# A change to a kernel

A Trainium2 kernel in raw Bass. Each change is traced through the code before it is run; then its result is given, and at the end why.

## The inputs

From the reference program:

~~~python
D_MODEL = 2048
BATCH = 1
SEQ = 256
DEPTH = 2
MIX_WIDTH = D_MODEL
MLSTM_WIDTH = MIX_WIDTH // 2
MLSTM_HEADS = 4
MLSTM_DV = MLSTM_WIDTH // MLSTM_HEADS
MLSTM_DK = MLSTM_DV // 2
MLSTM_CHUNK = 64
POOL_WIDTH = MIX_WIDTH - MLSTM_WIDTH
POOL_WINDOWS = (2, 4, 8, 16)
POOL_GROUP = POOL_WIDTH // len(POOL_WINDOWS)
EVEN_SIZES = (MLSTM_HEADS * MLSTM_DK, MLSTM_HEADS * MLSTM_DK, MLSTM_WIDTH, MLSTM_WIDTH, MLSTM_HEADS, MLSTM_HEADS, POOL_WIDTH)
EVEN_IN = sum(EVEN_SIZES)
GLA_HEADS = 4
GLA_DK_TOTAL = D_MODEL // 2
GLA_DV_TOTAL = D_MODEL
GLA_DK = GLA_DK_TOTAL // GLA_HEADS
GLA_DV = GLA_DV_TOTAL // GLA_HEADS
GLA_GATE_RANK = 16
GLA_TAU = 16.0
GLA_CHUNK = 32
ODD_SIZES = (GLA_DK_TOTAL, GLA_DK_TOTAL, GLA_DV_TOTAL, GLA_DV_TOTAL, GLA_GATE_RANK)
ODD_IN = sum(ODD_SIZES)
PEER_KEYS = 128
PEER_EXPERTS = PEER_KEYS * PEER_KEYS
PEER_HEADS = 8
PEER_QDIM = 256
PEER_HALF = PEER_QDIM // 2
PEER_TOPK = 16
PEER_BLOCK = 128
N_EVEN = (DEPTH + 1) // 2
N_ODD = DEPTH // 2
def setup_inputs(seed: int = 0) -> dict:
    key = jax.random.key(seed)
    ks = jax.random.split(key, 21)
    f32 = jnp.float32
    def nrm(k, shape, std):
        return jax.random.normal(k, shape, f32) * std
    def gain(k, shape):
        return 1.0 + 0.02 * jax.random.normal(k, shape, f32)
    return {
        'x': jax.random.normal(ks[0], (BATCH, SEQ, D_MODEL), f32),
        'e_norm': gain(ks[1], (N_EVEN, D_MODEL)),
        'e_w_in': nrm(ks[2], (N_EVEN, D_MODEL, EVEN_IN), D_MODEL ** -0.5),
        'e_b_igate': nrm(ks[3], (N_EVEN, MLSTM_HEADS), 0.1),
        'e_b_fgate': 3.0 + nrm(ks[4], (N_EVEN, MLSTM_HEADS), 0.5),
        'e_head_gain': gain(ks[5], (N_EVEN, MLSTM_WIDTH)),
        'e_w_pool': nrm(ks[6], (N_EVEN, len(POOL_WINDOWS), POOL_GROUP, POOL_GROUP), POOL_GROUP ** -0.5),
        'e_pool_scale': gain(ks[7], (N_EVEN, POOL_WIDTH)),
        'e_w_out': nrm(ks[8], (N_EVEN, MIX_WIDTH, D_MODEL), MIX_WIDTH ** -0.5),
        'o_norm': gain(ks[9], (N_ODD, D_MODEL)),
        'o_w_in': nrm(ks[10], (N_ODD, D_MODEL, ODD_IN), D_MODEL ** -0.5),
        'o_w_gate': nrm(ks[11], (N_ODD, GLA_GATE_RANK, GLA_DK_TOTAL), GLA_GATE_RANK ** -0.5),
        'o_b_gate': nrm(ks[12], (N_ODD, GLA_DK_TOTAL), 0.1),
        'o_head_gain': gain(ks[13], (N_ODD, GLA_DV_TOTAL)),
        'o_w_out': nrm(ks[14], (N_ODD, GLA_DV_TOTAL, D_MODEL), GLA_DV_TOTAL ** -0.5),
        'f_norm': gain(ks[15], (DEPTH, D_MODEL)),
        'f_w_q': nrm(ks[16], (DEPTH, D_MODEL, PEER_HEADS * PEER_QDIM), D_MODEL ** -0.5),
        'f_sub_keys': nrm(ks[17], (DEPTH, PEER_HEADS, 2, PEER_KEYS, PEER_HALF), PEER_HALF ** -0.5),
        'f_u': nrm(ks[18], (DEPTH, PEER_EXPERTS, D_MODEL), D_MODEL ** -0.5),
        'f_v': nrm(ks[19], (DEPTH, PEER_EXPERTS, D_MODEL), PEER_HEADS ** -0.5),
        'final_norm': gain(ks[20], (D_MODEL,)),
    }
def setup_inputs(seed=0):
    import zlib
    import numpy as np
    out = dict(_drawn_inputs(seed))
    spreads = {}
    factors = {'e_b_igate': 200.0, 'o_head_gain': 28.488, 'final_norm': 23.652}
    for name, (base, spread) in spreads.items():
        noise = np.random.default_rng([zlib.crc32(name.encode()), seed]).standard_normal(out[name].shape)
        drawn = base * np.exp(spread * noise) if base else spread * noise
        out[name] = jnp.asarray(drawn.astype(out[name].dtype))
    for name, factor in factors.items():
        out[name] = (out[name] * factor).astype(out[name].dtype)
    return out
~~~

## The kernel

This version passes the check below. Parts that the changes do not touch are left out, as marked.

~~~python
from contextlib import ExitStack
import concourse.bass as bass
import numpy as np
from concourse import mybir
F32 = mybir.dt.float32
F32R = mybir.dt.float32r
BF16 = mybir.dt.bfloat16
U32 = mybir.dt.uint32
ALU = mybir.AluOpType
ACT = mybir.ActivationFunctionType
AX = mybir.AxisListType
P = 128
D = 2048
T = 256
TB = T // P
KB = D // P
# ... lines 17 to 23 left out
G_TAU = 16.0
G_SUB = 16
N_KEYS = 128
# ... lines 27 to 43 stand in the diff
          ("qk", 1, 32), ("r", 1, 32), ("v", 1, 32), ("out", 1, 32), ("wq", 1, 32),
          ("u", 1, 256), ("vt", 1, 256)]
SLAB0, _n = {}, 0
for _name, _layer, _k in PHASES:
    SLAB0[_name, _layer] = _n
    _n += _k
# ... lines 50 to 56 stand in the diff
E_Q, E_K, E_V, E_SO = 8192, 9216, 10240, 12288
E_PAD, E_PW = 16, 16 + T
E_PT, E_S2, E_S4 = 14336, 16512, 18688
# ... lines 60 to 66 left out
def decoder_kernel(nc, x_in, dense0, dense1, u0, u1, v_tab, keys, gains, last_gain, gates_in, w_pool, inv_count,
                   w_glow, w_gate, out):
    ctx = ExitStack()
    with ctx:
        def sb(name, shape, dt=F32):
            return ctx.enter_context(nc.sbuf_tensor(name, shape, dt))
        def S(name):
            return ctx.enter_context(nc.semaphore(name))
        spill = nc.dram_tensor("x_spill", (P, TB * D), F32).ap()
        big = sb("big", [P, 32768])
        act_hi_t = sb("act_hi_t", [P, KB, T], F32R)
        act_lo_t = sb("act_lo_t", [P, KB, T], F32R)
# ... lines 79 to 81 left out
        w_hi = sb("w_hi", [P, RING, SLAB], F32R)
# ... lines 83 to 85 left out
        iota = sb("iota", [P, TOPK])
        iota2 = sb("iota2", [P, P, 2], BF16)
        ident = sb("ident", [P, P])
        zrow = sb("zrow", [1, P])
        epst = sb("epst", [P, 1])
        credit = sb("credit", [1, 2])
        tri01 = sb("tri01", [P, T])
# ... lines 93 to 107 stand in the diff
        ps = ctx.enter_context(nc.psum_tensor("ps", [P, 8, 512], F32))
        s_x = [S(f"s_x{c}") for c in range(4)]
        s_landed = [S(f"s_landed{s}") for s in range(RING)]
# ... lines 111 to 117 left out
        s_lo = S("s_lo")
        s_used = S("s_used")
        s_evac = S("s_evac")
# ... lines 121 to 136 left out
        s_tk = S("s_tk")
# ... lines 138 to 175 left out
        s_sc = S("s_sc")
        s_cvs = S("s_cvs")
        s_cexp = S("s_cexp")
        s_slots = S("s_slots")
        s_jt_ps = S("s_jt_ps")
        s_jt = S("s_jt")
        s_key1 = S("s_key1")
# ... lines 183 to 188 stand in the diff
        def at(o, n, k=None):
            a = big[:, o:o + n]
            return a if k is None else a.rearrange("p (k t) -> p k t", k=k)
        def pool_bank(j):
            return ps[:, (5, 6, 7, 2)[j // 2], T * (j % 2):T * (j % 2) + T]
# ... lines 194 to 201 left out
            return at(O_V + 1024 * (g % KE_BUFS), 1024, 8)
        G_PER = P // G_SUB
        def exp_count(g):
# ... lines 205 to 212 stand in the diff
        def banks(b, nb):
            return ps[:, b:b + nb, :].rearrange("p b n -> p (b n)")
        G_NORM = [0, 16, 32, 48]
# ... lines 216 to 237 left out
        def _(sp):
            for c in range(4):
                sp.dma_start(at(XT + 1024 * c, 1024), x_in[:, c // 2, 1024 * (c % 2):1024 * (c % 2 + 1)]).then_inc(s_x[c], 16)
            sp.dma_start(gain[:, :], gains).then_inc(s_gain, 16)
            def load(slot, n, src, wait=True):
                if wait:
                    sp.wait_ge(s_used, n - (RING - 1))
                sp.dma_start(w_raw[:, slot, :], src).then_inc(s_landed[slot], 16)
            for layer, (dense, u) in enumerate(((dense0, u0), (dense1, u1))):
                n0 = SLAB0["qk", layer]
                if layer == 0:
                    for s in range(RING):
                        load(s, s, dense[s], wait=False)
                with sp.Fori(1 if layer == 0 else 0, DENSE[layer] // RING) as i:
                    for s in range(RING):
                        load(s, i * RING + (n0 + s), dense[bass.ds(i * RING + s, 1)].rearrange("a p n -> (a p) n"))
                n0 = SLAB0["u", layer]
                with sp.Fori(0, 2 * N_KEYS // RING) as i:
                    for s in range(RING):
# ... lines 257 to 271 stand in the diff
                        sp.wait_ge(s_fin_act, c + 1)
                    else:
                        sp.wait_ge(s_fin, 4 * tb + c + 1 - 2 * tb)
                    sp.dma_start(out[:, tb, 512 * c:512 * (c + 1)], at(F_OUT + D * tb + 512 * c, 512)).then_inc(s_out, 16)
            sp.wait_ge(s_out, 128)
        @block.gpsimd
        def _(pool):
# ... lines 279 to 291 left out
            pool.dma_start(wg[:, :, 0:4], gates_in[:, 0:KB, 0:4]).then_inc(s_consts, 16)
# ... lines 293 to 344 left out
            def exponents():
# ... lines 346 to 349 left out
                pool.tensor_tensor(at(O_QE, 2048).rearrange("p (g t) -> p g t", t=G_SUB), b3,
                                   b3[:, :, mid:mid + 1].broadcast_to([P, 128, G_SUB]), ALU.subtract).then_inc(s_karg, 1)
                for g in range(T // G_SUB):
                    s0, n = g // G_PER * P, G_SUB * (g % G_PER + 1)
                    ref = G_SUB * g + mid
                    if g == 2:
                        for o, t in ((O_QX, P), (O_KX, 0)):
                            pool.tensor_tensor(at(o, 1024, 8), b8[:, :, t:t + P],
                                               b8[:, :, P - 1:P].broadcast_to([P, 8, P]), ALU.subtract).then_inc(s_karg, 1)
                    if g >= KE_BUFS:
                        pool.wait_ge(s_att_ps, att_count(g - KE_BUFS))
                    pool.tensor_tensor(ke_buf(g)[:, :, 0:n], b8[:, :, s0:s0 + n],
                                       b8[:, :, ref:ref + 1].broadcast_to([P, 8, n]), ALU.subtract).then_inc(s_karg, 1)
            for layer in range(2):
                if layer == 1:
                    whole(FILL["h", 1])
                    exponents()
                pool.wait_ge(s_xadd, rows_added(2 * layer + 1, 8))
                for c in range(PIECES):
# ... lines 369 to 379 stand in the diff
                    pool.dma_start(at(O_WGL, 256), w_glow).then_inc(s_consts, 16)
                    pool.dma_start(big[0:G_RANK, O_WGATE:O_WGATE + 1024], w_gate).then_inc(s_consts, 16)
                    pool.dma_start(at(K_KEYS, 2048), keys[1]).then_inc(s_keys, 16)
        @block.scalar
        def _(act):
# ... lines 385 to 390 left out
            def hi(slot, n):
                act.wait_ge(s_landed[slot], (n // RING + 1) * 16 if isinstance(n, int) else (n - slot) * 4 + 16)
                act.activation(w_hi[:, slot, :], w_raw[:, slot, :], ACT.Copy).then_inc(s_hi, 1)
# ... lines 394 to 397 left out
            def ahead(n0):
                hi(0, n0)
                hi(1, n0 + 1)
                flush()
                hi(2, n0 + 2)
                hi(3, n0 + 3)
            def stream(name, layer, nblocks, evac, after=None):
                n0 = SLAB0[name, layer]
                evac(0)
                if after:
                    after(-1)
                def turn(i):
                    hi(0, i * 4 + n0)
                    hi(1, i * 4 + (n0 + 1))
                    evac(i * 2 - 1)
                    if after:
                        after(i * 2 - 2)
                    hi(2, i * 4 + (n0 + 2))
                    hi(3, i * 4 + (n0 + 3))
                    evac(i * 2)
                    if after:
                        after(i * 2 - 1)
                with act.Fori(1, nblocks // 2) as i:
                    turn(i)
                def last():
                    evac(nblocks - 1)
                    if after:
                        after(nblocks - 2)
                        after(nblocks - 1)
                pending[0] = last
            def block_to(name, layer, o, func=ACT.Copy, width=T, skip=0, scale=1.0, hi_part=None):
                n0 = SLAB0[name, layer]
                turnwise = [0]
                def evac(b):
                    if isinstance(b, int):
                        par = b % 2
                        dst = at(o + skip + b * width, T)
                    else:
                        par = 1 - turnwise[0] % 2
                        turnwise[0] += 1
                        dst = big[:, bass.ds(b * width + (o + skip), T)]
# ... lines 439 to 637 left out
            def experts(layer):
                norm(2 * layer + 1, SLAB0["wq", layer])
                qbase = SLAB0["wq", layer]
                sc = at(K_SC, 4096).rearrange("p (b h c n) -> p b h c n", b=TB, h=HEADS, c=2)
                q_turn = [0]
                def q_evac(b):
                    if isinstance(b, int):
                        par = b % 2
                    else:
                        par = 1 - q_turn[0] % 2
# ... lines 648 to 653 left out
                def sc_save(q):
                    if isinstance(q, int):
                        if q < 0:
                            return
                        par, head = q % 2, q // 2
                        act.wait_ge(s_sc_ps, 16 * layer + q + 2)
                        act.activation(sc[:, :, head, par, :], bank(2 + par, T, TB), ACT.Copy).then_inc(s_sc, 1)
                    else:
                        par = s_turn[0] % 2
# ... lines 663 to 665 left out
                        dst = src.rearrange("p (a n) -> p a n", n=P)[:, 0:17:16, :]
                        act.activation(dst, bank(2 + par, T, TB), ACT.Copy).then_inc(s_sc, 1)
                stream("wq", layer, 16, q_evac, after=sc_save)
                ahead(SLAB0["u", layer])
                ubase = SLAB0["u", layer]
                def ge(b, par, first=False):
                    act.wait_ge(s_used, b * 2 + (ubase + 2))
                    dst = at(b * T, T) if isinstance(b, int) else big[:, bass.ds(b * T, T)]
                    act.activation(dst, bank(par, T), ACT.Gelu).then_inc(s_evac, 1)
                act.wait_ge(s_spill, 16 * PIECES * (layer + 1))
                ge(0, 0)
                for s in range(4):
                    hi(s, ubase + 4 + s)
                    if s % 2:
                        ge(s // 2 + 1, (s // 2 + 1) % 2)
                def u_turn(i):
                    for s in range(8):
# ... lines 683 to 721 stand in the diff
            experts(1)
            deviations(4)
            act.wait_ge(s_diag, TB * 4 + 2)
# ... lines 725 to 729 left out
        def _(dve):
# ... lines 731 to 735 left out
            def lo(slot, n):
                dve.wait_ge(s_hi, n + 1)
                dve.tensor_tensor(w_lo[:, slot, :], w_raw[:, slot, :], w_hi[:, slot, :].bitcast(F32),
                                  ALU.subtract).then_inc(s_lo, 1)
            def ahead(n0):
                for s in range(RING):
                    lo(s, n0 + s)
            def stream(name, layer, nslabs):
                n0 = SLAB0[name, layer]
                with dve.Fori(1, nslabs // RING) as i:
                    for s in range(RING):
                        lo(s, i * RING + (n0 + s))
# ... lines 748 to 988 left out
            tk_count = [0]
# ... lines 990 to 993 left out
            def topk_steps(i):
# ... lines 995 to 1022 left out
                if isinstance(i, int):
                    de, dc = e12[:, :, i, :], cv[:, i, :]
                else:
                    de = e12[:, :, bass.ds(i, 1), :].rearrange("p c a k -> p c (a k)")
                    dc = cv[:, bass.ds(i, 1), :].rearrange("p a k -> p (a k)")
                yield lambda: tk_chain(dve.tensor_reduce(de, pick.rearrange("p (c k j) -> p c k j", c=2, j=TOPK), AX.X, ALU.add))
# ... lines 1029 to 1064 stand in the diff
                pairs = rstd[:, :].rearrange("p (t x) -> p t x", x=2)
                for c in range(WPARTS):
# ... lines 1067 to 1159 stand in the diff
                    tb, c = BY_BANK[n]
                    if c < 2:
                        dve.wait_ge(s_used, vbase + 2 * N_KEYS - RING)
                    elif n < 7:
                        dve.wait_ge(s_ypart, 4 * layer + 1 + (n - 4) + 1)
                    else:
                        dve.wait_ge(s_used, vbase + 2 * N_KEYS)
# ... lines 1167 to 1170 left out
                if layer == 1:
                    dve.wait_ge(s_last_gain, 16)
                    dve.wait_ge(s_xadd, rows_added(k, 4))
                    for c in range(2):
                        dve.tensor_tensor(at(F_SCALED + 512 * c, 512), xs(1, c), at(F_GAIN + 512 * c, 512),
                                          ALU.mult).then_inc(s_scaled, 1)
# ... lines 1177 to 1202 left out
        def _(pe):
# ... lines 1204 to 1207 left out
            def half_block(slot, n, b, half, fill=None):
                pe.wait_ge(s_lo, n + 1)
                for k in range(8):
                    kb = 8 * half + k
                    if fill is not None:
                        pe.wait_ge(s_alo, KB * fill + max(kb, 3) + 1)
                    c = slice(P * k, P * (k + 1))
                    ins = three(ps[:, b, 0:T], w_hi[:, slot, c], w_lo[:, slot, c], act_hi_t[:, kb, :],
                                act_lo_t[:, kb, :], start=kb == 0, stop=kb == KB - 1)
                ins.then_inc(s_used, 1)
# ... lines 1218 to 1240 left out
            def v_groups(layer, ngroups):
                n0 = SLAB0["v", layer]
                for g in range(ngroups):
                    if g >= 2:
                        pe.wait_ge(s_vevac, 4 * layer + 2 * (g - 1))
                    for q in range(8):
# ... lines 1247 to 1257 left out
                        ins.then_inc(s_used, 1)
            def turn(k):
                for tb in range(TB):
                    pe.wait_ge(s_diag, TB * k + tb + 1)
# ... lines 1262 to 1264 left out
            def out_gemm(layer, beside):
                n0 = SLAB0["out", layer]
                def piece(g, q, tb):
                    for k in range(2):
                        kb = 2 * q + k
                        if g == 0 and tb == 0:
                            pe.wait_ge(s_alo, KB * FILL["y", layer] + kb + 1)
                        c = slice(512 * k, 512 * (k + 1))
                        t = slice(P * tb, P * (tb + 1))
                        o = bank(OUT_BANKS[layer][g % 2][tb])
                        pe.matmul(o, act_lo_t[:, kb, t], w_hi[:, q % 4, c], start=kb == 0, stop=False)
                        pe.matmul(o, act_hi_t[:, kb, t], w_lo[:, q % 4, c], start=False, stop=False)
                        ins = pe.matmul(o, act_hi_t[:, kb, t], w_hi[:, q % 4, c], start=False, stop=kb == KB - 1)
                    return ins
# ... lines 1279 to 1295 stand in the diff
                turn(0)
                gemm("qk", 0, 8, fill=FILL["h", 0])
                pe.wait_ge(s_pool, POOL_CONSTS)
# ... lines 1299 to 1307 left out
                def scores(h):
                    if h == 0:
                        pe.wait_ge(s_rows, 1)
                        pe.wait_ge(s_vevac, 4)
                        pe.wait_ge(s_evac, BLOCK0["p", 0])
# ... lines 1313 to 1325 left out
                def outputs(h):
# ... lines 1327 to 1332 left out
                    for vt in range(2):
                        v = [at(E_V + 1024 * sb_ + 256 * h + P * vt, P) for sb_ in range(2)]
                        pe.matmul(ps[:, 7, T * vt:T * vt + T], v[0], w[:, 0:T], start=True, stop=True)
                        pe.matmul(ps[:, 7, T * vt + P:T * vt + T], v[1], w[:, T:384], start=False, stop=False,
                                  skip_group_check=True)
# ... lines 1338 to 1357 left out
                def blocks(name, beside):
# ... lines 1359 to 1371 left out
            def odd():
# ... lines 1373 to 1426 left out
                def o_head(h):
# ... lines 1428 to 1431 left out
                    for vt in range(4):
# ... lines 1433 to 1436 left out
                        ins = pe.matmul(ps[:, b, o + P:o + T], v[1], w[1][:, P:T], start=False, stop=False,
                                        skip_group_check=True)
# ... lines 1439 to 1448 left out
                v0 = SLAB0["v", 1]
# ... lines 1450 to 1470 left out
            def experts(layer):
                pe.wait_ge(s_keys, 16 * (layer + 1))
                def key_scores(q, par=None):
                    par = q % 2 if par is None else par
                    pe.wait_ge(s_evac, q + (BLOCK0["wq", layer] + 1))
                    if not (isinstance(q, int) and q < 2):
                        pe.wait_ge(s_sc, q + 16 * layer)
# ... lines 1478 to 1483 left out
                ub, u0_ = BLOCK0["u", layer], SLAB0["u", layer]
                def u_turn(i, after=None):
                    for b in range(4):
                        pe.wait_ge(s_evac, i * 4 + (ub + b - 1))
                        for half in range(2):
                            s = 2 * b + half
# ... lines 1490 to 1495 stand in the diff
                    pe.wait_ge(s_slots, layer + 1)
                    for c in range(2):
                        for tb in range(TB):
                            pe.transpose(ps[:, 3, T * c + P * tb:T * c + P * (tb + 1)],
                                         e12[:, c, HEADS * tb:HEADS * (tb + 1), :].rearrange("p h k -> p (h k)"),
                                         ident[:, :])
                    for tb in range(TB):
                        ins = pe.transpose(ps[:, 4, P * tb:P * (tb + 1)],
# ... lines 1504 to 1572 stand in the diff
                            ins.then_inc(s_ypart, 1)
                if layer == 0:
# ... lines 1575 to 1581 left out
def lay_out(x, e_norm, e_w_in, e_b_igate, e_b_fgate, e_head_gain, e_w_pool, e_pool_scale, e_w_out,
            o_norm, o_w_in, o_w_gate, o_b_gate, o_head_gain, o_w_out,
            f_norm, f_w_q, f_sub_keys, f_u, f_v, final_norm):
    def blocks(w):
# ... lines 1586 to 1630 left out
~~~

## The check

Each version is built for the chip and then run in the instruction-level simulator with its race detector on. The run must end, and the outputs must be finite and agree with the reference within bounds. A version can fail by a data race, a semaphore race, a deadlock, NaN or inf, wrong values, a read of memory that it has not written, or a refusal by the build. The simulator fills memory that was never written with NaN and refuses most reads of bytes that still belong to an earlier tile.

## Change 1, to the kernel above

~~~diff
--- before.py
+++ after.py
@@ -27,17 +27,17 @@
 HEADS = 8
 TOPK = 16
 ITEMS = TB * HEADS
-PARTS = 2
-HALF = N_KEYS // PARTS
-SC_TOKENS = 32
+DIRECT = N_KEYS // 2
+SC_TOKENS = 16
 SC_TURNS = T // SC_TOKENS
 WPARTS = 3
 PIECES = 8
 PIECE = KB * T // PIECES
-SC_FIRST = HALF // 4 + 1
-COEFFS = 2 * HALF + (N_KEYS - HALF)
+SC_FIRST = DIRECT // 4
+V_TURN = 8
 SLAB = 1024
 RING = 4
+HELD = 3
 NEG = -1e30
 PHASES = [("qk", 0, 16), ("v", 0, 16), ("p", 0, 16), ("o", 0, 16), ("out", 0, 32), ("wq", 0, 32),
           ("u", 0, 256), ("vt", 0, 256),
@@ -50,7 +50,9 @@
 BLOCK0, _n = {}, 0
 for _name, _layer, _k in PHASES:
     BLOCK0[_name, _layer] = _n
-    if _name not in ("v", "vt", "out"):
+    if _name == "u":
+        _n += DIRECT
+    elif _name not in ("v", "vt", "out"):
         _n += _k // 2
 DENSE = [sum(k for n, l, k in PHASES if l == layer and n not in ("u", "vt")) for layer in range(2)]
 XT, HT = 0, 4096
@@ -93,15 +95,15 @@
         stdv_base = nc.sbuf_base
         stdv = sb("stdv", [P, T])
         diag = stdv[:, :].rearrange("p (b t) -> p b t", b=TB)
-        key1 = nc.alloc_sbuf_tensor_at("key1", [P, 4, HALF, 2], BF16, offset=stdv_base)
+        key1 = nc.alloc_sbuf_tensor_at("key1", [P, 2, P, 2], BF16, offset=stdv_base)
         rstd = sb("rstd", [P, T])
         small = sb("small", [P, 16])
         ssq, msum, root, rroot = small[:, 0:8], small[:, 8:10], small[:, 10:12], small[:, 12:14]
         e12_base = nc.sbuf_base
         e12 = sb("e12", [P, 2, ITEMS, TOPK])
         cv = sb("cv", [P, ITEMS, TOPK])
-        hot1 = nc.alloc_sbuf_tensor_at("hot1", [P, 4, WPARTS, HALF, 2], BF16, offset=e12_base)
-        hot2 = sb("hot2", [P, 4, P, 2], BF16)
+        hot1 = nc.alloc_sbuf_tensor_at("hot1", [P, 2, WPARTS, P, 2], BF16, offset=e12_base)
+        hot2 = sb("hot2", [P, 2, P, 2], BF16)
         csum = sb("csum", [P, ITEMS])
         jt = sb("jt", [P, 2, T], BF16)
         jw = sb("jw", [P, T // 2, WPARTS, 2], BF16)
@@ -183,6 +185,9 @@
         s_hot1 = S("s_hot1")
         s_hot2 = S("s_hot2")
         s_hot_free = S("s_hot_free")
+        s_ones = S("s_ones")
+        s_gelu = S("s_gelu")
+        s_mix = S("s_mix")
         s_g = S("s_g")
         s_chi = S("s_chi")
         s_clo = S("s_clo")
@@ -205,8 +210,6 @@
             return g + (2 if g < 2 else 4)
         def att_count(g):
             return g + (1 if g < 2 else 2)
-        def sc_turns(layer, part):
-            return (layer * PARTS + part) * SC_TURNS
         def bank(b, n=512, k=None):
             a = ps[:, b, 0:n]
             return a if k is None else a.rearrange("p (k t) -> p k t", k=k)
@@ -257,15 +260,13 @@
                         load(s, i * RING + (n0 + s), u[bass.ds(i * RING + s, 1)].rearrange("a p n -> (a p) n"))
                 n0 = SLAB0["vt", layer]
                 vrows = v_tab[layer].rearrange("(e p) (h n) -> e p h n", p=P, h=2)
-                for h in range(2):
-                    with sp.Fori(0, HALF // RING) as i:
-                        for s in range(RING):
-                            load(s, i * RING + (n0 + HALF * h + s),
-                                 vrows[bass.ds(i * RING + s, 1), :, h, :].rearrange("a p n -> (a p) n"))
-                with sp.Fori(HALF // 4, N_KEYS // 4) as i:
-                    for s in range(2 * RING):
-                        load(s % RING, i * 2 * RING + (n0 + s),
-                             vrows[bass.ds(i * RING + s % RING, 1), :, s // RING, :].rearrange("a p n -> (a p) n"))
+                with sp.Fori(0, (N_KEYS - 4) // 2) as i:
+                    for s in range(RING):
+                        load(s, i * RING + (n0 + s),
+                             vrows[bass.ds(i * 2 + s // 2, 1), :, s % 2, :].rearrange("a p n -> (a p) n"))
+                for s in range(8):
+                    load(s % RING, n0 + 2 * (N_KEYS - 4) + s,
+                         vrows[N_KEYS - 4 + s % 4:N_KEYS - 3 + s % 4, :, s // 4, :].rearrange("a p n -> (a p) n"))
             for tb in range(TB):
                 for c in range(4):
                     if (tb, c) in ((1, 0), (1, 1)):
@@ -369,11 +370,13 @@
                     pool.wait_ge(s_used, SLAB0["wq", layer] + 3 * c + 1)
                     pool.dma_start(spill[:, PIECE * c:PIECE * (c + 1)], at(XT + PIECE * c, PIECE)).then_inc(s_spill, 16)
                 pool.wait_ge(s_spill, 16 * PIECES * (layer + 1))
+                pool.wait_ge(s_slots, layer + 1)
+                pool.memset(at(DIRECT * T, (N_KEYS - DIRECT) * T), 1.0).then_inc(s_ones, 1)
                 for c in range(PIECES):
-                    pool.wait_ge(s_used, SLAB0["vt", layer] + HALF + KB + 4 * c)
+                    pool.wait_ge(s_used, SLAB0["vt", layer] + 2 * KB + RING + 4 * c)
                     pool.dma_start(at(XT + PIECE * c, PIECE), spill[:, PIECE * c:PIECE * (c + 1)]).then_inc(s_reload, 16)
                 if layer == 1:
-                    pool.wait_ge(s_used, SLAB0["vt", 1] + 2 * HALF + RING)
+                    pool.wait_ge(s_used, SLAB0["vt", 1] + N_KEYS + RING)
                     pool.dma_start(at(F_GAIN, D), last_gain).then_inc(s_last_gain, 16)
                 if layer == 0:
                     pool.wait_ge(s_used, SLAB0["qk", 1])
@@ -683,39 +686,54 @@
                         hi(s % 4, i * 8 + (ubase + s))
                         if s % 2:
                             ge(i * 4 + (s // 2 - 1), (s // 2 + 1) % 2)
-                with act.Fori(1, ITEMS) as i:
+                with act.Fori(1, SC_FIRST - 1) as i:
                     u_turn(i)
                 act.wait_ge(s_cvs, layer + 1)
                 act.activation(cv[:, :, :], cv[:, :, :], ACT.Exp).then_inc(s_cexp, 1)
-                with act.Fori(ITEMS, N_KEYS // 4) as i:
-                    u_turn(i)
+                u_turn(SC_FIRST - 1)
+                def inside(b, par):
+                    act.wait_ge(s_used, b * 2 + (ubase + 2))
+                    act.activation(bank(par, T), bank(par, T), ACT.Gelu).then_inc(s_gelu, 1)
+                def mix_turn(i):
+                    for s in range(8):
+                        hi(s % 4, i * 8 + (ubase + s))
+                        if s % 2:
+                            b = i * 4 + (s // 2 - 1)
+                            if isinstance(b, int) and b < DIRECT:
+                                ge(b, b % 2)
+                            else:
+                                inside(b, (s // 2 + 1) % 2)
+                mix_turn(SC_FIRST)
+                with act.Fori(SC_FIRST + 1, N_KEYS // 4) as i:
+                    mix_turn(i)
                 vbase = SLAB0["vt", layer]
-                hi(0, vbase)
-                hi(1, vbase + 1)
-                act.wait_ge(s_g, SC_TURNS * 4 * (2 * layer + 1) + 4)
-                act.wait_ge(s_used, vbase - 1)
                 def c_hi(block_, buf):
                     src = at(block_ * T, T) if isinstance(block_, int) else big[:, bass.ds(block_ * T, T)]
                     act.activation(act_hi_t[:, buf, :], src, ACT.Copy).then_inc(s_chi, 1)
-                for b in range(4):
-                    c_hi(b, b)
-                ge(N_KEYS - 1, 1)
+                hi(0, vbase)
+                hi(1, vbase + 1)
+                act.wait_ge(s_g, SC_TURNS * 4 * (layer + 1) + 4)
+                act.wait_ge(s_used, vbase - 1)
+                c_hi(0, 0)
+                c_hi(1, 1)
+                inside(N_KEYS - 1, 1)
                 hi(2, vbase + 2)
                 hi(3, vbase + 3)
-                for s in range(4, 8):
-                    hi(s % 4, vbase + s)
-                    c_hi(s, s)
-                for h in range(2):
-                    with act.Fori(1 - h, HALF // 8) as i:
-                        for s in range(8):
-                            hi(s % 4, i * 8 + (vbase + HALF * h + s))
-                            c_hi(i * 8 + s, s)
-                act.wait_ge(s_g, SC_TURNS * 8 * (layer + 1) + 4)
-                with act.Fori(HALF // 4, N_KEYS // 4) as i:
-                    for s in range(8):
-                        hi(s % 4, i * 8 + (vbase + s))
-                        if s < 4:
-                            c_hi(i * 4 + s, s)
+                def v_blocks(i, blocks):
+                    for q in blocks:
+                        hi(2 * q % 4, i * 2 * V_TURN + (vbase + 2 * q))
+                        c_hi(i * V_TURN + q, q)
+                        hi(2 * q % 4 + 1, i * 2 * V_TURN + (vbase + 2 * q + 1))
+                v_blocks(0, range(2, V_TURN))
+                act.wait_ge(s_mix, (N_KEYS - DIRECT) * (layer + 1))
+                with act.Fori(1, N_KEYS // V_TURN - 1) as i:
+                    v_blocks(i, range(V_TURN))
+                i = N_KEYS // V_TURN - 1
+                v_blocks(i, range(V_TURN - 4))
+                for s in range(8):
+                    hi(s % 4, vbase + 2 * N_KEYS - 8 + s)
+                    if s < 4:
+                        c_hi(N_KEYS - 4 + s, V_TURN - 4 + s)
             even()
             experts(0)
             odd()
@@ -1029,36 +1047,40 @@
                 yield lambda: tk_chain(dve.tensor_copy(dc, tv))
             def experts(layer):
                 norm(2 * layer + 1, FILL["k", layer], SLAB0["wq", layer])
-                stream("wq", layer, 32)
                 ubase = SLAB0["u", layer]
-                ahead(ubase)
-                dve.wait_ge(s_sc, 16 * (layer + 1) + 1)
-                def u_turn(i, slabs, with_topk):
-                    steps = list(topk_steps(i)) if with_topk else []
-                    if with_topk:
-                        dve.sem_clear(s_tk)
-                        tk_count[0] = 0
+                def topk_turn(item, n0, slabs):
+                    steps = list(topk_steps(item))
+                    dve.sem_clear(s_tk)
+                    tk_count[0] = 0
                     per = -(-len(steps) // len(slabs))
                     for s in slabs:
-                        lo(s % 4, i * 8 + (ubase + s))
+                        lo(s % 4, n0 + s)
                         for _ in range(per):
                             if steps:
                                 steps.pop(0)()
-                u_turn(0, range(4, 8), True)
-                with dve.Fori(1, ITEMS) as i:
-                    u_turn(i, range(8), True)
+                qbase = SLAB0["wq", layer]
+                with dve.Fori(1, 6) as i:
+                    for s in range(RING):
+                        lo(s, i * RING + (qbase + s))
+                dve.wait_ge(s_sc, 16 * layer + 3)
+                topk_turn(0, qbase + 24, range(8))
+                ahead(ubase)
+                dve.wait_ge(s_sc, 16 * (layer + 1) + 1)
+                topk_turn(1, ubase, range(4, 8))
+                with dve.Fori(1, ITEMS - 1) as i:
+                    topk_turn(i + 1, i * 8 + ubase, range(8))
                 chain(dve.tensor_copy(csum[:, :], cv[:, :, 0:1].rearrange("p i k -> p (i k)")))
                 dve.tensor_tensor(cv[:, :, :], cv[:, :, :], csum[:, :].unsqueeze(2).broadcast_to([P, ITEMS, TOPK]),
                                   ALU.subtract).then_inc(s_cvs, 1)
-                lo(0, ubase + 8 * ITEMS)
-                lo(1, ubase + 8 * ITEMS + 1)
+                lo(0, ubase + 8 * (SC_FIRST - 1))
+                lo(1, ubase + 8 * (SC_FIRST - 1) + 1)
                 dve.wait_ge(s_cexp, layer + 1)
                 chain(dve.tensor_reduce(csum[:, :], cv[:, :, :], AX.X, ALU.add))
                 chain(dve.reciprocal(csum[:, :], csum[:, :]))
                 dve.tensor_tensor(cv[:, :, :], cv[:, :, :], csum[:, :].unsqueeze(2).broadcast_to([P, ITEMS, TOPK]),
                                   ALU.mult).then_inc(s_slots, 1)
                 for s in range(2, 8):
-                    lo(s % 4, ubase + 8 * ITEMS + s)
+                    lo(s % 4, ubase + 8 * (SC_FIRST - 1) + s)
                 dve.wait_ge(s_jt_ps, layer + 1)
                 dve.tensor_copy(jt[:, :, :].rearrange("p c t -> p (c t)"), bank(3))
                 chain(dve.tensor_copy(rstd[:, :], bank(4, T)))
@@ -1067,93 +1089,79 @@
                     chain(dve.tensor_copy(jw[:, :, c, :], pairs))
                     if c < WPARTS - 1:
                         chain(dve.tensor_tensor(pairs, pairs, jw[:, :, c, :], ALU.subtract))
-                def spread(part, i, k):
-                    dve.wait_ge(s_hot_free, i * 8 + (sc_turns(layer, part) * 8 + 2 * (k + 1) + 2))
-                    grid = at(HALF * T * part, HALF * T).rearrange("p (e t) -> p e t", t=T)
-                    t0 = i * SC_TOKENS + 8 * k
-                    dst = grid[:, :, t0:t0 + 8] if isinstance(i, int) else grid[:, :, bass.ds(t0, 8)]
-                    dve.tensor_tensor(dst, dst, bank(4 + k).rearrange("p (t e) -> p e t", t=8),
+                done = SC_TURNS * layer
+                def spread(i, k):
+                    dve.wait_ge(s_hot_free, i * 8 + (done * 8 + 2 * (k + 1) + 2))
+                    grid = at(0, N_KEYS * T).rearrange("p (e t) -> p e t", t=T)
+                    t0 = i * SC_TOKENS + 4 * k
+                    dst = grid[:, :, t0:t0 + 4] if isinstance(i, int) else grid[:, :, bass.ds(t0, 4)]
+                    dve.tensor_tensor(dst, dst, bank(4 + k).rearrange("p (t e) -> p e t", t=4),
                                       ALU.mult).then_inc(s_g, 1)
-                def scatter(part, i, s, first=False):
-                    done = sc_turns(layer, part)
-                    if s in (4, 6):
-                        spread(part, i, (s - 4) // 2)
-                    elif s in (0, 2) and not first:
-                        spread(part, i - 1, s // 2 + 2)
+                def one_hots(i, s):
                     dve.wait_ge(s_hot_free, i * 8 + (done * 8 + s + 1))
-                    t0, b = i * SC_TOKENS + 4 * s, 2 * (s % 2)
-                    num = jt[:, :, t0:t0 + 4] if isinstance(i, int) else jt[:, :, bass.ds(t0, 4)]
-                    num = num.rearrange("p c (a x) -> p c a x", x=2)
-                    p0 = i * (SC_TOKENS // 2) + 2 * s
-                    w = jw[:, p0:p0 + 2, :, :] if isinstance(i, int) else jw[:, bass.ds(p0, 2), :, :]
-                    dve.tensor_tensor(key1[:, b:b + 2, :, :],
-                                      iota2[:, HALF * part:HALF * (part + 1), :].unsqueeze(1).broadcast_to([P, 2, HALF, 2]),
-                                      num[:, 0, :, :].unsqueeze(2).broadcast_to([P, 2, HALF, 2]),
+                    t0, p0, b = i * SC_TOKENS + 2 * s, i * (SC_TOKENS // 2) + s, s % 2
+                    num = jt[:, :, t0:t0 + 2] if isinstance(i, int) else jt[:, :, bass.ds(t0, 2)]
+                    w = jw[:, p0:p0 + 1, :, :] if isinstance(i, int) else jw[:, bass.ds(p0, 1), :, :]
+                    w = w.rearrange("p a c x -> p (a c) x")
+                    dve.tensor_tensor(key1[:, b, :, :], iota2[:, :, :], num[:, 0, :].unsqueeze(1).broadcast_to([P, P, 2]),
                                       ALU.is_equal).then_inc(s_key1, 1)
-                    dve.tensor_tensor(hot2[:, b:b + 2, :, :], iota2[:, :, :].unsqueeze(1).broadcast_to([P, 2, P, 2]),
-                                      num[:, 1, :, :].unsqueeze(2).broadcast_to([P, 2, P, 2]),
+                    dve.tensor_tensor(hot2[:, b, :, :], iota2[:, :, :], num[:, 1, :].unsqueeze(1).broadcast_to([P, P, 2]),
                                       ALU.is_equal).then_inc(s_hot2, 1)
                     dve.wait_ge(s_key1, i * 8 + (done * 8 + s + 1))
-                    dve.tensor_tensor(hot1[:, b:b + 2, :, :, :],
-                                      key1[:, b:b + 2, :, :].unsqueeze(2).broadcast_to([P, 2, WPARTS, HALF, 2]),
-                                      w.unsqueeze(3).broadcast_to([P, 2, WPARTS, HALF, 2]),
-                                      ALU.mult).then_inc(s_hot1, 1)
-                def scatter_rest(part):
-                    for k in (2, 3):
-                        spread(part, SC_TURNS - 1, k)
-                dve.wait_ge(s_evac, BLOCK0["u", layer] + HALF)
-                for s in range(8):
-                    lo(s % 4, ubase + 8 * SC_FIRST + s)
-                    scatter(0, 0, s, first=True)
+                    dve.tensor_tensor(hot1[:, b, :, :, :],
+                                      key1[:, b, :, :].unsqueeze(1).broadcast_to([P, WPARTS, P, 2]),
+                                      w.unsqueeze(2).broadcast_to([P, WPARTS, P, 2]), ALU.mult).then_inc(s_hot1, 1)
+                def mix(b, par):
+                    dve.wait_ge(s_gelu, b + ((N_KEYS - DIRECT) * layer - DIRECT + 1))
+                    dst = at(b * T, T) if isinstance(b, int) else big[:, bass.ds(b * T, T)]
+                    dve.tensor_tensor(dst, dst, bank(par, T), ALU.mult).then_inc(s_mix, 1)
+                def scatter_turn(i):
+                    for s in range(8):
+                        if s % 2:
+                            b = i * 4 + (SC_FIRST * 4 + (s - 5) // 2)
+                            if not (isinstance(b, int) and b < DIRECT):
+                                mix(b, (s - 5) // 2 % 2)
+                        lo(s % 4, i * 8 + (ubase + 8 * SC_FIRST + s))
+                        if s in (4, 6):
+                            spread(i, (s - 4) // 2)
+                        elif s in (0, 2) and not isinstance(i, int):
+                            spread(i - 1, s // 2 + 2)
+                        one_hots(i, s)
+                dve.wait_ge(s_evac, BLOCK0["u", layer] + DIRECT)
+                dve.wait_ge(s_ones, layer + 1)
+                scatter_turn(0)
                 with dve.Fori(1, SC_TURNS) as i:
-                    for s in range(8):
-                        lo(s % 4, i * 8 + (ubase + 8 * SC_FIRST + s))
-                        scatter(0, i, s)
-                for s in range(4):
-                    lo(s, ubase + 8 * (SC_FIRST + SC_TURNS) + s)
-                scatter_rest(0)
-                for s in range(4, 8):
-                    lo(s % 4, ubase + 8 * (SC_FIRST + SC_TURNS) + s)
-                with dve.Fori(SC_FIRST + SC_TURNS + 1, N_KEYS // 4) as i:
-                    for s in range(8):
-                        lo(s % 4, i * 8 + (ubase + s))
+                    scatter_turn(i)
                 vbase = SLAB0["vt", layer]
-                lo(0, vbase)
-                lo(1, vbase + 1)
+                m0 = N_KEYS * layer
                 def c_lo(block_, m, buf):
                     dve.wait_ge(s_chi, m + 1)
                     src = at(block_ * T, T) if isinstance(block_, int) else big[:, bass.ds(block_ * T, T)]
                     dve.tensor_tensor(act_lo_t[:, buf, :], src, act_hi_t[:, buf, :].bitcast(F32),
                                       ALU.subtract).then_inc(s_clo, 1)
-                m0 = COEFFS * layer
-                scatter(1, 0, 0, first=True)
-                scatter(1, 0, 1, first=True)
-                for b in range(4):
-                    c_lo(b, m0 + b, b)
+                mix(N_KEYS - 2, 0)
+                lo(0, vbase)
+                spread(SC_TURNS - 1, 2)
+                lo(1, vbase + 1)
+                spread(SC_TURNS - 1, 3)
+                c_lo(0, m0, 0)
+                c_lo(1, m0 + 1, 1)
+                mix(N_KEYS - 1, 1)
                 lo(2, vbase + 2)
                 lo(3, vbase + 3)
-                scatter(1, 0, 2, first=True)
-                scatter(1, 0, 3, first=True)
-                dve.wait_ge(s_evac, BLOCK0["u", layer] + N_KEYS)
-                for s in range(4, 8):
-                    lo(s % 4, vbase + s)
-                    c_lo(s, m0 + s, s)
-                    scatter(1, 0, s, first=True)
-                with dve.Fori(1, SC_TURNS) as i:
-                    for s in range(8):
-                        lo(s % 4, i * 8 + (vbase + s))
-                        c_lo(i * 8 + s, i * 8 + (m0 + s), s)
-                        scatter(1, i, s)
-                scatter_rest(1)
-                with dve.Fori(0, HALF // 8) as i:
-                    for s in range(8):
-                        lo(s % 4, i * 8 + (vbase + HALF + s))
-                        c_lo(i * 8 + s, i * 8 + (m0 + HALF + s), s)
-                with dve.Fori(HALF // 4, N_KEYS // 4) as i:
-                    for s in range(8):
-                        lo(s % 4, i * 8 + (vbase + s))
-                        if s < 4:
-                            c_lo(i * 4 + s, i * 4 + (m0 + HALF + s), s)
+                def v_blocks(i, blocks):
+                    for q in blocks:
+                        lo(2 * q % 4, i * 2 * V_TURN + (vbase + 2 * q))
+                        c_lo(i * V_TURN + q, i * V_TURN + (m0 + q), q)
+                        lo(2 * q % 4 + 1, i * 2 * V_TURN + (vbase + 2 * q + 1))
+                v_blocks(0, range(2, V_TURN))
+                with dve.Fori(1, N_KEYS // V_TURN - 1) as i:
+                    v_blocks(i, range(V_TURN))
+                v_blocks(N_KEYS // V_TURN - 1, range(V_TURN - 4))
+                for s in range(8):
+                    lo(s % 4, vbase + 2 * N_KEYS - 8 + s)
+                    if s < 4:
+                        c_lo(N_KEYS - 4 + s, m0 + N_KEYS - 4 + s, V_TURN - 4 + s)
                 dve.wait_ge(s_reload, 16 * PIECES * (layer + 1))
                 k = 2 * layer + 2
                 def add(n):
@@ -1279,17 +1287,17 @@
                 for g in range(4):
                     if g >= 2:
                         pe.wait_ge(s_xadd, rows_added(2 * layer + 1, 2 * (g - 1)))
-                    for q in range(8 if g < 3 else 4):
+                    for q in range(8 if g < 3 else 8 - HELD):
                         pe.wait_ge(s_lo, n0 + 8 * g + q + 1)
                         piece(g, q, 0)
                         piece(g, q, 1).then_inc(s_used, 1)
                         if g == 0 and q in beside:
                             beside[q]()
-                for q in range(4, 8):
+                for q in range(8 - HELD, 8):
                     pe.wait_ge(s_lo, n0 + 24 + q + 1)
                     ins = piece(3, q, 0)
                 ins.then_inc(s_ypart, 1)
-                for q in range(4, 8):
+                for q in range(8 - HELD, 8):
                     piece(3, q, 1).then_inc(s_used, 1)
                 turn(2 * layer + 1)
             def even():
@@ -1490,6 +1498,16 @@
                             half_block(s % 4, i * 8 + (u0_ + s), b % 2, half)
                             if after:
                                 after(s)
+                def scatter_turn(i):
+                    for b in range(4):
+                        if isinstance(i, int) and b < 2:
+                            pe.wait_ge(s_evac, ub + DIRECT + b - 1)
+                        else:
+                            pe.wait_ge(s_mix, i * 4 + ((N_KEYS - DIRECT) * layer + b - 1))
+                        for half in range(2):
+                            s = 2 * b + half
+                            scatter(i, s)
+                            half_block(s % 4, i * 8 + (u0_ + 8 * SC_FIRST + s), b % 2, half)
                 def slots(s):
                     if s != 3:
                         return
@@ -1504,69 +1522,65 @@
                                            cv[:, HEADS * tb:HEADS * (tb + 1), :].rearrange("p h k -> p (h k)"),
                                            ident[:, :])
                     ins.then_inc(s_jt_ps, 1)
-                def scatter(part, i, s):
-                    done = sc_turns(layer, part)
+                def scatter(i, s):
+                    done = SC_TURNS * layer
                     if s % 2 == 0:
                         pe.wait_ge(s_g, i * 4 + (done * 4 + s // 2 + 1))
                     pe.wait_ge(s_hot2, i * 8 + (done * 8 + s + 1))
                     pe.wait_ge(s_hot1, i * 8 + (done * 8 + s + 1))
-                    for x in range(4):
-                        t = 4 * (s % 2) + x
+                    for x in range(2):
+                        t = 2 * (s % 2) + x
                         for c in range(WPARTS):
-                            ins = pe.matmul(ps[:, 4 + s // 2, HALF * t:HALF * (t + 1)], hot2[:, t // 2, :, t % 2],
-                                            hot1[:, t // 2, c, :, t % 2], start=c == 0, stop=c == WPARTS - 1)
+                            ins = pe.matmul(ps[:, 4 + s // 2, P * t:P * (t + 1)], hot2[:, s % 2, :, x],
+                                            hot1[:, s % 2, c, :, x], start=c == 0, stop=c == WPARTS - 1)
                     ins.then_inc(s_hot_free, 1)
                 with pe.Fori(0, SC_FIRST - 1) as i:
                     u_turn(i)
                 u_turn(SC_FIRST - 1, slots)
-                with pe.Fori(0, SC_TURNS) as i:
-                    u_turn(i + SC_FIRST, lambda s: scatter(0, i, s))
-                with pe.Fori(SC_FIRST + SC_TURNS, N_KEYS // 4) as i:
-                    u_turn(i)
-                def open_banks(first):
-                    for b in range(first, first + 4):
-                        pe.matmul(ps[:, b, 0:2], zrow[0:1, :], zrow[0:1, 0:2], start=True, stop=False,
-                                  skip_group_check=True)
-                v0, m0 = SLAB0["vt", layer], COEFFS * layer
-                def v_slab(i, s, half, buf):
-                    pe.wait_ge(s_lo, i * 8 + (v0 + s + 1))
-                    for tb in range(TB):
-                        for n in range(2):
-                            ins = v_piece(s, half, buf, tb, n)
-                    ins.then_inc(s_used, 1)
-                def v_piece(s, half, buf, tb, n):
+                scatter_turn(0)
+                with pe.Fori(1, SC_TURNS) as i:
+                    scatter_turn(i)
+                v0, m0 = SLAB0["vt", layer], N_KEYS * layer
+                def v_piece(s, half, buf, tb, n, first=False):
                     t, c = slice(P * tb, P * (tb + 1)), slice(512 * n, 512 * (n + 1))
                     o = bank(4 * half + 2 * n + tb)
-                    pe.matmul(o, act_lo_t[:, buf, t], w_hi[:, s % 4, c], start=False, stop=False, skip_group_check=True)
+                    pe.matmul(o, act_lo_t[:, buf, t], w_hi[:, s % 4, c], start=first, stop=False, skip_group_check=True)
                     pe.matmul(o, act_hi_t[:, buf, t], w_lo[:, s % 4, c], start=False, stop=False, skip_group_check=True)
                     return pe.matmul(o, act_hi_t[:, buf, t], w_hi[:, s % 4, c], start=False, stop=False,
                                      skip_group_check=True)
-                pe.wait_ge(s_evac, ub + N_KEYS)
-                open_banks(0)
-                with pe.Fori(0, SC_TURNS) as i:
-                    for s in range(8):
-                        pe.wait_ge(s_clo, i * 8 + (m0 + s + 1))
-                        v_slab(i, s, 0, s)
-                        scatter(1, i, s)
-                pe.wait_ge(s_g, SC_TURNS * 8 * (layer + 1) + 4)
-                open_banks(4)
-                with pe.Fori(SC_TURNS, 2 * SC_TURNS) as i:
-                    for s in range(8):
-                        pe.wait_ge(s_clo, i * 8 + (m0 + s + 1))
-                        v_slab(i, s, 1, s)
-                def rest(i, slabs):
-                    for s in slabs:
-                        if s < 4:
-                            pe.wait_ge(s_clo, i * 4 + (m0 + HALF + s + 1))
-                        v_slab(i, s, s // 4, s % 4)
-                with pe.Fori(HALF // 4, N_KEYS // 4 - 1) as i:
-                    rest(i, range(8))
-                rest(N_KEYS // 4 - 1, range(4))
-                pe.wait_ge(s_lo, v0 + 2 * N_KEYS)
+                def v_blocks(i, blocks):
+                    for q in blocks:
+                        pe.wait_ge(s_clo, i * V_TURN + (m0 + q + 1))
+                        first = isinstance(i, int) and i == 0 and q == 0
+                        for half in range(2):
+                            s = 2 * q + half
+                            pe.wait_ge(s_lo, i * 2 * V_TURN + (v0 + s + 1))
+                            if first and half:
+                                pe.wait_ge(s_g, SC_TURNS * 4 * (layer + 1) + 4)
+                            for n in (1, 0):
+                                for tb in range(TB):
+                                    if first and not half and n == 0:
+                                        pe.wait_ge(s_mix, (N_KEYS - DIRECT) * (layer + 1) - 1 + tb)
+                                    ins = v_piece(s, half, q, tb, n, first)
+                            ins.then_inc(s_used, 1)
+                v_blocks(0, range(V_TURN))
+                with pe.Fori(1, N_KEYS // V_TURN - 1) as i:
+                    v_blocks(i, range(V_TURN))
+                v_blocks(N_KEYS // V_TURN - 1, range(V_TURN - 4))
+                for s in range(8 - HELD):
+                    if s < 4:
+                        pe.wait_ge(s_clo, m0 + N_KEYS - 4 + s + 1)
+                    pe.wait_ge(s_lo, v0 + 2 * N_KEYS - 8 + s + 1)
+                    for tb in range(TB):
+                        for n in range(2):
+                            ins = v_piece(s, s // 4, V_TURN - 4 + s % 4, tb, n)
+                    ins.then_inc(s_used, 1)
                 for tb in range(TB):
                     for n in range(2):
-                        for s in range(4, 8):
-                            ins = v_piece(s, 1, s % 4, tb, n)
+                        for s in range(8 - HELD, 8):
+                            if tb == 0 and n == 0:
+                                pe.wait_ge(s_lo, v0 + 2 * N_KEYS - 8 + s + 1)
+                            ins = v_piece(s, 1, V_TURN - 4 + s % 4, tb, n)
                             if tb == 1 and n == 1:
                                 ins.then_inc(s_used, 1)
                         if tb == 0 or n == 0:
~~~

### Trace

1. The diff, hunk by hunk.
 - Constants: DIRECT = 64, SC_TOKENS = 16, SC_TURNS = 16, SC_FIRST = 16, V_TURN = 8, HELD = 3.
 - BLOCK0: "u" now adds 64 to the s_evac count.
 - key1, hot1 and hot2 take new shapes. s_ones, s_gelu and s_mix are new.
 - SP: V slabs load as (block, half) pairs, the last eight with half 0 first.
 - Pool: waits on s_slots, sets blocks 64..127 of `big` to 1.0, and moves its reload waits.
 - ACT: `inside` applies Gelu in PSUM for blocks 64 and up; the c_hi order changes.
 - DVE: top-k starts one item earlier; one 128-key scatter; `mix`; new c_lo order.
 - PE: HELD in out_gemm, `scatter_turn`, `v_blocks`, a held tail.

2. Space. Old key1 is 4·64·2·2 = 1024 B and new is 2·128·2·2 = 1024 B, equal to stdv's 256·4. Old hot1 is 4·3·64·2·2 = 3072 B and new is 2·3·128·2·2 = 3072 B. e12 is 2·16·16·4 = 2048 B and cv 1024 B, so 3072 B holds hot1 exactly. hot2 shrinks from 2048 to 1024 B.

3. Does hot1 overwrite e12 or cv while they are read? The transposes read both before s_jt_ps, and DVE waits on s_jt_ps before the jt copy. Does key1 collide with stdv or diag? The norm is finished before top-k, and `turn` has consumed diag before the wq slabs.

4. Slab numbering. Direct u blocks are 0..63. `scatter_turn(i)` on PE covers slabs 8·16+8i.. up to 8·31+7 = 255, which is all 256. SP loads 62 turns of four slabs (248) plus 8, which is 256. In the final eight, s % 4 picks blocks 124..127 and s // 4 picks the half. ACT and DVE use 2·256−8... here N_KEYS = 128, so `vbase + 2 * N_KEYS - 8` = vbase+248. That matches.

5. ACT evacuation. ge(0); the prologue gives ge(1), ge(2) at s=1,3. u_turn(i) gives 4i−1..4i+2, so Fori(1, 15) reaches 58 and u_turn(15) gives 59..62. mix_turn(16) has b = 64−1 = 63, ge(63, 1), then 64, 65, 66 inside at par (s//2+1)%2 = 0, 1, 0. Block parity agrees. mix_turn(31) reaches 126, then inside(127, 1). The s_gelu total is 64 per layer.

6. ge(63) for a block below 64 writes columns up to 64·256 = 16384, and Pool's memset covers 16384..32767. Who else occupies that area? K_SC and K_KEYS lie on lines left out, as do the top-k scratch buffers. K_KEYS is read by the key scores, finished with wq, and sc by top-k, finished by s_slots. XT at 0..4095 is spilled before ge(0). The s_slots wait places the memset after top-k. Layer 1's key reload follows Pool's later waits.

7. Does the memset finish in time for spread(0, 0)? DVE waits `s_ones, layer + 1` before scatter_turn(0). It also waits s_evac at BLOCK0["u"]+64, ge(63), which ACT issues at s=1 of mix_turn(16). ge(63) waits s_used ≥ ubase+128, so PE must finish slab 127. DVE issued lo for slabs through 127 before the jt copy, so slab 127 is ready. PE's u_turn(15) calls slots(3) in the middle; s_slots comes after lo(0), lo(1) of turn 15. PE at s=3 needs lo through slab 123, but DVE only issues 122.. after s_slots, which needs s_cexp from ACT. ACT's exp sits before u_turn(15), after turn 14. It closes.

8. hi(0) for slab 128 in mix_turn(16) needs slot 0 landed and w_hi[0] free; ge(62) waits s_used ≥ ubase+126, so slab 124 and slab 125 are done.

9. DVE's scatter_turn(0): s=1 gives b = 64 + (−4)//2 = 62, skipped; s=3 gives 64+(−1) = 63, skipped; s=5 gives 64, mix par 0; s=7 gives 65, par 1. At turn i, s=1 has (−2)%2 = 0 with b = 4i+62. Last turn: 122..125, then mix(126, 0) and mix(127, 1). The mix wait for b=64 is s_gelu ≥ 64−64+1 = 1. For layer 1 it is 65, which fits.

10. Is mix ordered against spread on the same bytes? mix and spread both multiply `big` in place. Blocks 64 and up hold ones, then take the coefficient for token groups and the Gelu in any order, so the product is commutative. Spread covers all 128 blocks × 4 tokens, mix one block × 256 tokens. mix(64) then spread(0, 1) on DVE touch the same element with no semaphore. The VectorE page warns that a same-engine read-after-write without a semaphore can be stale in a writer's tail. Between mix at s=5 and the next spread at s=6 lie `lo`, `one_hots(5)` and its s_key1 wait, met on a later instruction's completion; PE's s_hot_free wait adds more. mix at s=7 precedes one_hots(7), with its s_key1 wait. At s=4 spread is followed by one_hots(4) with an s_key1 wait before mix at s=5. In the tail, spread(15, 2), lo(1), spread(15, 3) write disjoint tokens; mix(126), lo(0), spread(15, 2) overlap in block 126.

11. Does that last pair have an ordering wait? spread(15, 2) waits s_hot_free ≥ 15·8+2·3+2 = 128, which PE raises after hot pairs, not after mix. lo(0, vbase) waits s_hi ≥ vbase+1, from ACT, also unrelated to mix. The kernel elsewhere has the same shape: old spread then c_lo waited on s_chi, itself behind s_g. Earlier spreads write disjoint tokens. Whether the detector wants a semaphore between adjacent DVE instructions is seen in the code: `chain(...)` and the s_key1 wait guard dependent pairs. At mix(126) one unwaited instruction, lo(0), lies between, and the skill's DVE page says one intervening DVE op removes the staleness measured.

12. Does any later wait fix mix(126) earlier than spread(15, 2)? Program text gives `mix(N_KEYS - 2, 0)`, `lo(0, vbase)`, `spread(SC_TURNS - 1, 2)`. lo's wait on hi(0, vbase) does not depend on mix(126), because ACT's hi(0, vbase) follows inside(126), which needs s_mix only through block 124. The steady turn differs little: mix at s=1, `lo(1)`, one_hots(1) with its s_key1 wait, then spread at s=2; there the s_key1 increment comes from an instruction after mix on an in-order engine. spread at s=0 is followed by one_hots(0) with its wait, then mix at s=1. So only the tail has a bare pair, also spread(15, 3) then mix(127), between which c_lo waits s_chi, and ACT's c_hi waits `s_g ≥ SC_TURNS*4*(layer+1)+4`.

13. That s_g value: is it consistent? Spreads per layer are 64; the existing +4 offset implies four initial increments on unseen lines. The value 64(layer+1)+4 is all spreads, and spread(15, 3) is the last. mix(127) is thus ordered. c_hi(0) and c_hi(1) read complete blocks 0 and 1, both direct.

14. PE bank hazards. scatter_turn writes bank b%2 after s_mix ≥ 4i+b−1: at i=1, b=0, s_mix ≥ 3 means blocks 64..66 mixed, while bank 0 was last block 66. Correct. Turn 0, b=2 waits s_mix ≥ 1, block 64. Scatter banks 4..7 wait s_g. v_blocks q=0, half 0: n=1 uses banks 2, 3, free long before (bank 3 was read by the jt copy); bank 4 (transpose) was read by the chained rstd copy. n=0 uses banks 0 and 1, after s_mix 63 and 64. Half 1 waits s_g 64(layer+1)+4. Start flags: n loops (1, 0), and `first` opens each bank once with start=True on its first matmul, full 512 columns.

15. Deadlock at the start of V: half 0, n=0, tb=1 needs mix(127), which needs c_lo(0), c_lo(1) and inside(127). ACT's inside(127) waits s_used ≥ vbase, all u slabs; DVE's spreads need scatter through 15. No cycle.

16. act_hi_t buffer reuse: c_hi(i·8+q, q) follows hi(2q%4, slab 16i+2q), with nothing printed in hi but s_landed. That slab landed after s_used ≥ n−3, so block 8(i−1)+q is long consumed. Early c_hi(0), c_hi(1) wait s_used ≥ vbase−1. Tail buffers 4..7 for 124..127 follow q in 0..3. c_hi(124) after hi(slab 248): block 116 slabs 232, 233 are used.

17. Reload of XT piece c (blocks 2c·… 512 columns = 2 blocks) waits vbase + 36 + 4c: slabs through 35+4c, blocks 0..17+2c. Pieces sit at XT+512c, blocks 2c, 2c+1. last_gain waits vbase+132, 66 blocks; F_GAIN's offset is left out.

18. HELD = 3 in the tails: slabs 253..255 are held, slots 1..3, and s_used still rises by 8 per group. s_ypart is met before their release. SP's loads then wait for s_used, which is ordered. `add(n)` for c < 2 waits s_used ≥ vbase+252: banks 0..3 (half 0) close at slab 251. It holds, with 253 the count before the held part.

19. First top-k: item 0 runs with `s_sc ≥ 16*layer+3`. s_sc evidently starts with one extra, so 3 means q=0 and 1, head 0 both halves. Item 0 is tb 0, head 0. DVE reaches it after lo of 24 slabs; ACT's q_evac buffers and sc saves are separate columns. PE's wq slabs 24..31 get lo inside that turn, while `s_sc` 3 comes early. sem_clear(s_tk) is preceded by nothing new. Item 15 is i = 14 + 1, in Fori(1, 15), slabs 8i up to 119; then 120.. = 8·15. It matches.

20. Weighing: the counts, banks and buffers close. The riskiest access is DVE's in-place product on block 126, `mix(N_KEYS - 2, 0)` then `spread(SC_TURNS - 1, 2)`, with no semaphore between and only one operation between; the hidden scratch layout under Pool's memset is next, guarded by `pool.wait_ge(s_slots, layer + 1)`. The spread does wait on one of PE's last scatters, whose `s_g` waits do not reach this mix. In code this careful about s_key1 and `chain`, a race on that pair stays possible, yet PE's first V slab and ACT wait on completed mixes. The balance leans to a pass.

Verdict before the run: it passes the check (chance of passing: 62 in 100).

### Result

The version failed with a data race.

~~~text
RaceCondition: Single-core race (core 0)
READ(big) without proper synchronization with prior op WRITE(big) which is DVE instruction #1419, but this READ is only synchronized with DVE instructions through #1416.
Prior Instruction I-3745 : DVE TensorTensor wait:S[s_gelu]>=63 out=[dt.float32@big_set+32256:[[32768, 128], [1, 256]]] in=[dt.float32@big_set+32256:[[32768, 128], [1, 256]], dt.float32@ps_set:[[4096, 128], [1, 256]]] op=AluOpType.mult  update:S[s_mix]++1
Current Instruction I-3749 : DVE TensorTensor wait:S[s_hot_free]>=128 out=[dt.float32@big_set+248:[[32768, 128], [256, 128], [1, 4]]] in=[dt.float32@big_set+248:[[32768, 128], [256, 128], [1, 4]], dt.float32@ps_set+3072:[[4096, 128], [1, 128], [128, 4]]] op=AluOpType.mult  update:S[s_g]++1
~~~

## Trying a fix

Steps 11, 12 and 20 name it: I-3745 at offset 32256 (block 126) is `mix(N_KEYS - 2, 0)`, #1419, and I-3749 is `spread(SC_TURNS - 1, 2)`, synchronized only through #1416. The spread must wait for that mix's `s_mix` increment; the looped pairs already have `s_key1` waits.

~~~diff
--- before.py
+++ after.py
@@ -1142,4 +1142,5 @@
                 mix(N_KEYS - 2, 0)
                 lo(0, vbase)
+                dve.wait_ge(s_mix, (N_KEYS - DIRECT) * (layer + 1) - 1)
                 spread(SC_TURNS - 1, 2)
                 lo(1, vbase + 1)
~~~

Each layer raises `s_mix` 64 times, and `mix(126)` brings it to 64 * (layer + 1) - 1, so the wait covers exactly that write before either tail spread. It depends only on an earlier DVE instruction, so no cycle appears. `mix(127)` stays ordered through `s_g` and `s_chi`. The V phase, the reload and layer 1 had not yet run under the detector, and a second fault could hide there, though their printed counts close. Chance of passing: 80 in 100.

The patched version passed the check.

The pass confirms the cause, and the patch cures the fault: one wait for the 63rd mix of the layer orders both tail spreads after block 126. The patched version was not run on a chip. It gives up only a possible overlap of that mix with the first tail spread, and no part of the change. The other printed places where `mix` and `spread` overlap already have a wait, so none needs mending.

## Why change 1 failed

The rule that decides comes from the message: program order on DVE is not synchronization, so an in-place product needs a wait that covers the earlier write, or an explicit drain after it. Before the change DVE had no `mix`: ACT wrote these blocks, and DVE waited on `s_evac` before it scattered into them.

On a chip, not run, the Trainium skill's VectorE page measured stale same-engine reads, and found that one intervening DVE operation removes them. `lo(0, vbase)` is such an operation, so no harm is shown, though that is a measurement and no guarantee.

The trace in hindsight. Steps 10 to 12 isolated the exact pair and found no wait that covers it. Step 11 then leaned on "one intervening DVE op removes the staleness measured", and step 20 leaned to a pass. That concerns measured chip data, while the check includes a race detector. The printed wait on `s_key1` before hot1 showed that a dependent DVE pair is ordered by semaphore here; the `chain(...)` calls point the same way, though the body of `chain` is left out.

Step 10 says that `mix(64)` and `spread(0, 1)` touch the same element "with no semaphore"; the `s_key1` wait in `one_hots(5)`, which the step itself goes on to name, orders them. Step 10 also says the `s_hot_free` wait "adds more". It adds nothing for the newest mix: the `s_mix` waits that PE's `scatter_turn` places before its scatters reach only older mixes. Before the scatter that likely brings `s_hot_free` to 128, the wait is `s_mix` ≥ 15·4 + 2 − 1 = 61, block 124.

Step 12 calls the tail's first pair the bare one but overlooks that `spread(SC_TURNS - 1, 3)` overlaps block 126 too, again with no wait on that mix. The patched version's wait stands before both spreads. Step 12's `s_chi` argument for `mix(N_KEYS - 1, 1)` holds. Step 20's remark that PE and ACT wait on completed mixes orders nothing for this DVE read.

To carry over. When a loop's last trip is peeled into a tail, recheck each dependent pair, also one on a single engine: the wait that ordered it in the loop (here `s_key1` inside `one_hots`) may be missing. Under this race detector an intervening operation does not replace a semaphore wait.
